# A change to a kernel

A Trainium2 kernel in raw Bass. Each change is traced through the code before it is run; then its result is given, and at the end why.

## The inputs

From the reference program:

~~~python
D_MODEL = 1024
BATCH = 1
SEQ = 2048
DEPTH = 1
CHUNK = 64
Q_BLOCK = 128
EPS = 1e-6
NEG_INF = -1e30
ATT_HEADS = 8
ATT_KV_HEADS = 2
ATT_HEAD_DIM = 64
ATT_Q_WIDTH = ATT_HEADS * ATT_HEAD_DIM
ATT_KV_WIDTH = ATT_KV_HEADS * ATT_HEAD_DIM
IDX_HEADS = 8
IDX_DIM = 32
TOPK_MAX = 256
ROPE_THETA = 500000.0
ROPE_FRACTION = 4
MLSTM_HEADS = 4
MLSTM_HEAD_DIM = 128
MLSTM_WIDTH = MLSTM_HEADS * MLSTM_HEAD_DIM
CONV_WIDTH = 4
N_GROUPS = 4
EXPERTS_PER_GROUP = 8
N_EXPERTS = N_GROUPS * EXPERTS_PER_GROUP
TOP_K_EXPERTS = 2
D_EXPERT = 512
MOE_BLOCK = 128
SPLIT_SIZES = (ATT_Q_WIDTH, ATT_KV_WIDTH, ATT_KV_WIDTH,
               IDX_HEADS * IDX_DIM, IDX_DIM, IDX_HEADS,
               MLSTM_WIDTH, MLSTM_WIDTH, MLSTM_WIDTH, MLSTM_WIDTH,
               MLSTM_HEADS, MLSTM_HEADS,
               D_MODEL, D_MODEL)
D_IN_PROJ = sum(SPLIT_SIZES)
kernel_name = 'hybrid_dsa_mlstm_hmoe_block'
~~~

The reference program's inputs, by name, type and shape:

~~~text
x: float32 [1, 2048, 1024]
positions: int32 [1, 2048]
g_norm_mix: float32 [1, 1024]
w_in: float32 [1, 1024, 5168]
g_q_att: float32 [1, 64]
g_k_att: float32 [1, 64]
w_conv_mlstm: float32 [1, 4, 1024]
b_conv_mlstm: float32 [1, 1024]
b_igate: float32 [1, 4]
b_fgate: float32 [1, 4]
g_norm_mlstm_out: float32 [1, 512]
w_proj_att: float32 [1, 512, 1024]
w_proj_mlstm: float32 [1, 512, 1024]
w_out: float32 [1, 1024, 1024]
g_norm_moe: float32 [1, 1024]
w_router_group: float32 [1, 1024, 4]
b_router_group: float32 [1, 4]
w_router_expert: float32 [1, 1024, 32]
b_router_expert: float32 [1, 32]
w_exp_gate: float32 [1, 32, 1024, 512]
w_exp_up: float32 [1, 32, 1024, 512]
w_exp_down: float32 [1, 32, 512, 1024]
~~~

## The kernel

This version passes the check below. Parts that the changes do not touch are left out, as marked.

~~~python
import math
from contextlib import ExitStack
import concourse.bass as bass
from concourse import mybir
import numpy as np
F32 = mybir.dt.float32
F32R = mybir.dt.float32r
BF16 = mybir.dt.bfloat16
I32 = mybir.dt.int32
U32 = mybir.dt.uint32
ALU = mybir.AluOpType
ACT = mybir.ActivationFunctionType
AX = mybir.AxisListType
P = 128
SEQ, DM = 2048, 1024
NT = SEQ // P
KT = DM // P
NCH = SEQ // 512
EPS = 1e-6
# ... lines 20 to 22 left out
IH, ID = 8, 32
TOPK = 256
CONV = 4
MH, MD = 4, 128
# ... lines 27 to 38 left out
START = 1
PRIMED = 16
USED, LAST, EMPTY = NBLK + 2, NBLK + 3, NBLK + 4
class Steps:
    def __init__(self, eng, sem):
        self.eng, self.sem, self.done, self.at, self.k = eng, sem, 0, 0, 0
    def __call__(self, ins):
        ins.then_inc(self.sem, 1)
        self.k += 1
        self.eng.wait_ge(self.sem, self.at + (self.done + self.k))
    def body(self, at):
        self.at, self.k = at, 0
    def end(self, trips, per):
        assert self.k == per, (self.k, per)
        self.done, self.at, self.k = self.done + trips * per, 0, 0
class Prog:
# ... lines 55 to 65 left out
    def semaphores(self, c, prefix="", from_start=""):
        nc, held, first = self.nc, [], from_start.split()
        def release():
            nc.clear_and_free_semaphores(held)
            nc.all_engine_barrier()
        def sem(name):
            held.append(nc.alloc_semaphore(prefix + name))
            if name in first:
                nc.gpsimd.sem_inc(held[-1], START)
            return held[-1]
        c.callback(release)
        return sem
# ... lines 78 to 83 left out
def identity(nc, pool, tile, sem):
    nc.gpsimd.memset(tile, 0.0).then_inc(sem, 1)
    pool.wait_ge(sem, 1)
    nc.gpsimd.affine_select(out=tile, in_=tile, compare_op=ALU.not_equal, fill=1.0, base=0,
                            pattern=[[-1, P]], channel_multiplier=1).then_inc(sem, 1)
def rope_freqs():
    return [float(np.float32(np.float64(ROPE_THETA) ** (-2.0 * j / 16))) for j in range(8)]
def merge_and_output(pg, LG, BI):
# ... lines 92 to 96 left out
    ORDER = [4, 5, 6, 7, 0, 1, 2, 3]
    LASTM = NGRP * KT - 1
    with ExitStack() as c:
        sb = lambda n, s, d=F32: c.enter_context(nc.sbuf_tensor("o_" + n, s, d))
        sem = pg.semaphores(c, "o_")
# ... lines 102 to 105 left out
        w_hi, w_lo = sb("w_hi", [P, KT, DM], F32R), sb("w_lo", [P, KT, DM], F32R)
# ... lines 107 to 109 left out
        X, XN, XT, SQ = sb("x", [P, 2, DM]), sb("xn", [P, 2, DM]), sb("xT", [P, KT, P]), sb("sq", [P, DM], BF16)
        G, WR = sb("gain", [P, DM]), sb("wr", [P, KT, NR])
        ss, rt, rs = (sb(n, [P, 2]) for n in ("ss", "rt", "rs"))
        eps, IDN = sb("eps", [P, 1]), sb("ident", [P, P])
        pm = c.enter_context(nc.psum_tensor("o_pm", [P, 2, 2, W], F32))
        po = c.enter_context(nc.psum_tensor("o_po", [P, DM], F32))
        pt = c.enter_context(nc.psum_tensor("o_pt", [P, KT // 2, P], F32))
# ... lines 117 to 120 left out
        w_in = [sem(f"w_in{k}") for k in range(2)]
        x_in = [sem(f"x_in{b}") for b in range(2)]
        st1 = [pg.sw_sem(f"x1_stored{b}") for b in range(2)]
        stn = [pg.sw_sem(f"xn_stored{b}") for b in range(2)]
        (consts, setup, sum_in, rec_ok, rec_st, rec_in, n_ok, yh, yl, ph, pl, wh, wl) = (sem(n) for n in (
            "consts", "setup", "sum_in", "rec_ok", "rec_st", "rec_in", "normed", "y_hi_ok", "y_lo_ok", "p_hi_ok", "p_lo_ok", "w_hi_ok", "w_lo_ok"))
# ... lines 127 to 129 left out
        block = c.enter_context(nc.Block())
# ... lines 131 to 208 left out
        def _(pool):
            identity(nc, pool, IDN[:, :], setup)
            nc.gpsimd.memset(eps[:, :], EPS).then_inc(setup, 1)
            for t in range(NT):
                rows, b = slice(t * P, (t + 1) * P), t % 2
                pool.wait_ge(x1_ok, t + 1)
                pool.dma_start(x1_d[rows, :], X[:, b, :]).then_inc(st1[b], 16)
                pool.wait_ge(xn_ok, t + 1)
                pool.dma_start(xn_d[rows, :], XN[:, b, :]).then_inc(stn[b], 16)
            for b in range(2):
                pool.wait_ge(st1[b], 8 * NT)
                pool.wait_ge(stn[b], 8 * NT)
        @block.scalar
        def _(act):
# ... lines 223 to 250 left out
            def squares(t):
                b = t % 2
                act.wait_ge(x1_ok, t + 1)
                if t:
                    act.wait_ge(sq_ok, t)
                if t >= 2:
                    act.wait_ge(rs_ok, t - 1)
                nc.scalar.activation(SQ[:, :], X[:, b, :], ACT.Square, accum_out=ss[:, b:b + 1]).then_inc(sq_ok, 1)
                act.wait_ge(sq_ok, t + 1)
                nc.scalar.activation(rt[:, b:b + 1], ss[:, b:b + 1], ACT.Sqrt, bias=eps[:, :], scale=1.0 / DM).then_inc(rt_ok, 1)
# ... lines 261 to 430 left out
def route_and_experts(pg, LG, BI):
    nc, i = pg.nc, pg.i
    yb_d = pg.dram("slot_out", (SLOTS, DM))
    NR, KH, XBUF, YBUF = NG + NE, DE // P, 8, 4
    NU = KT + KH
    with ExitStack() as c:
        sb = lambda n, s, d=F32: c.enter_context(nc.sbuf_tensor("e_" + n, s, d))
        sem = pg.semaphores(c, "e_", "y_ps ya_ok yv_ok")
        raw = sb("raw", [P, NU, 1024])
        w_hi, w_lo = sb("w_hi", [P, NU, 1024], F32R), sb("w_lo", [P, NU, 1024], F32R)
# ... lines 441 to 444 left out
        h_hi, h_lo = sb("h_hi", [P, KH, P], F32R), sb("h_lo", [P, KH, P], F32R)
# ... lines 446 to 448 left out
        IDN = sb("ident", [P, P])
# ... lines 450 to 455 left out
        X = work
        YG = [raw[:, 2 * b:2 * b + 2, :] for b in range(YBUF)]
        room = work[:, :, :].rearrange("p a b -> p (a b)")
        at = 0
# ... lines 460 to 480 left out
        w_in = [sem(f"w{u}") for u in range(NU)]
        held, z_st = sem("held"), sem("zeros_stored")
        (r_set, own, ex_in, ex_ok, cnt_in, cnt_ps, ef_in, ef_ps, be_ok, hot_ok, blk_ok, row_ok, tab_ps, tab_ok) = (sem("r_" + n) for n in (
            "set", "own", "ex_in", "ex_ok", "cnt_in", "cnt_ps", "ef_in", "ef_ps", "be_ok", "hot_ok", "blk_ok", "row_ok", "tab_ps", "tab_ok"))
# ... lines 485 to 489 left out
        (setup, gh, gl, dh, dl, xt_ps, xh_ok, xl_ok, gu_ps, sg_ok, h_ok, ht_ps, hh_ok, hl_ok, y_ps, ya_ok, yv_ok) = (
            sem(n) for n in ("setup", "gate_up_hi", "gate_up_lo", "down_hi", "down_lo", "xt_ps", "xh_ok", "xl_ok", "gu_ps", "sg_ok", "h_ok", "ht_ps",
                             "hh_ok", "hl_ok", "y_ps", "ya_ok", "yv_ok"))
        ix_ok = sem("ix_ok")
        x_in, y_st = pg.sw_sem("e_x_in"), pg.sw_sem("e_y_st", primed=True)
        block = c.enter_context(nc.Block())
# ... lines 496 to 501 left out
        def _(sp):
# ... lines 503 to 520 left out
            used, end = blocks_in_use(sp)
# ... lines 522 to 547 left out
        def _(pool):
# ... lines 549 to 564 left out
            used, end = blocks_in_use(pool)
# ... lines 566 to 579 left out
            pool.wait_ge(x_in, 16)
            gather(1, 1)
            with pool.Fori(0, NBLK // 2) as t:
                for b in range(2):
                    n = 2 * t + b + 1
                    with pool.If(n < used):
                        pool.wait_ge(x_in, 16 * n + 16)
# ... lines 587 to 591 left out
            pool.wait_ge(x_in, 16 * used + 16)
# ... lines 593 to 603 left out
        def _(pe):
# ... lines 605 to 608 left out
            pe.wait_ge(setup, 2)
# ... lines 610 to 618 left out
            used, end = blocks_in_use(pe)
            def rows_t(n, b):
                pe.wait_ge(x_in, 16 * n + 16)
# ... lines 622 to 625 left out
            def gate_up(n):
                pe.wait_ge(xl_ok, n + 1)
                pe.wait_ge(h_ok, n)
                for k in range(KT):
                    pe.wait_ge(gl, n * KT + (k + 1))
                    for r, (x, w) in enumerate(((x_hi, w_hi), (x_hi, w_lo), (x_lo, w_hi))):
# ... lines 632 to 640 left out
            def down(n):
                pe.wait_ge(hl_ok, n + 1)
                pe.wait_ge(ya_ok, n + START)
                pe.wait_ge(yv_ok, n + START)
                for k in range(KH):
                    pe.wait_ge(dl, n * KH + (k + 1))
                    for r, (h, w) in enumerate(((h_hi, w_hi), (h_hi, w_lo), (h_lo, w_hi))):
# ... lines 648 to 654 left out
            with pe.Fori(0, NBLK // 2) as t:
# ... lines 656 to 662 left out
            hidden_t(end)
            down(end)
        @block.scalar
        def _(act):
# ... lines 667 to 670 left out
            for u in range(EARLY):
                act.wait_ge(w_in[u], 32)
                nc.scalar.copy(w_hi[:, u, :], raw[:, u, :]).then_inc(gh, 1)
            act.wait_ge(hot_ok, 1)
            nc.scalar.activation(in_blk[:, :, 0, :], hot, ACT.Identity, scale=pf[:, :]).then_inc(blk_ok, 1)
            used, end = blocks_in_use(act)
            def rows(n):
                act.wait_ge(xt_ps, n + 1)
                act.wait_ge(gu_ps, n * KT)
                nc.scalar.copy(x_hi[:, :, :], psX[:, :, :]).then_inc(xh_ok, 1)
            def gate_up_weights(n, lo, hi, first=False):
                for u in range(lo, hi):
                    act.wait_ge(w_in[u], 32 * n + 32)
                    if not first:
                        act.wait_ge(gu_ps, (n - 1) * KT + (u + 1))
                    nc.scalar.copy(w_hi[:, u, :], raw[:, u, :]).then_inc(gh, 1)
# ... lines 687 to 690 left out
            def down_operands(n):
                act.wait_ge(ht_ps, n + 1)
                act.wait_ge(y_ps, n + START)
                nc.scalar.copy(h_hi[:, :, :], psH[:, :, :]).then_inc(hh_ok, 1)
                for k in range(KH):
                    act.wait_ge(w_in[KT + k], 16 * n + 16)
                    nc.scalar.copy(w_hi[:, KT + k, :], raw[:, KT + k, :]).then_inc(dh, 1)
            def result(n):
                act.wait_ge(y_ps, n + 1 + START)
                act.wait_ge(y_st, 16 * n + PRIMED)
                nc.scalar.copy(Y[:, 0:512], psY[:, 0:512]).then_inc(ya_ok, 1)
            act.wait_ge(xt_ps, 1)
            nc.scalar.copy(x_hi[:, :, :], psX[:, :, :]).then_inc(xh_ok, 1)
            gate_up_weights(0, EARLY, KT, first=True)
# ... lines 705 to 708 left out
            with act.Fori(1, NBLK) as n:
# ... lines 710 to 716 left out
            down_operands(end)
            result(end)
# ... lines 719 to 723 left out
        @block.vector
        def _(dve):
            s = Steps(dve, own)
# ... lines 727 to 743 left out
            v.tensor_tensor(ge, groups, gm[:, :, :].broadcast_to([P, NT, NG]), ALU.subtract).then_inc(ex_in, 1)
# ... lines 745 to 750 left out
            v.tensor_tensor(df[:, :, :], m2[:, :, :], m1[:, :, :], ALU.subtract).then_inc(ex_in, 1)
# ... lines 752 to 755 left out
            s(v.reciprocal(GA[:, 0, :], dn[:, :, 0]))
# ... lines 757 to 771 left out
            s(v.tensor_scalar(nb[:, :], nb[:, :], MAGIC, None, ALU.subtract))
            s(v.tensor_scalar(nb[:, 0:1], nb[:, 0:1], 1.0, None, ALU.max))
            s(v.tensor_tensor_scan(be[:, :], nb[:, :], nb[:, :], 0.0, ALU.add, ALU.bypass))
            s(v.tensor_tensor(bs[:, 0, :], be[:, :], nb[:, :], ALU.subtract))
            v.tensor_scalar(le[:, :], be[:, :], pf[:, :], 0.0, ALU.is_le, ALU.add, accum_out=ef[:, :]).then_inc(ef_in, 1)
# ... lines 777 to 783 left out
            s(v.tensor_scalar(BLf[:, :, :], BLf[:, :, :], MAGIC, MAGIC, ALU.add, ALU.subtract))
            v.tensor_tensor(hot, BLf[:, :, :].broadcast_to([P, 2 * NT, NBLK]), cf[:, :, 0:NBLK].broadcast_to([P, 2 * NT, NBLK]), ALU.is_equal).then_inc(hot_ok, 1)
            s(v.scalar_tensor_tensor(out=ROWf[:, :, :], in0=BLf[:, :, :], scalar=-float(P), in1=SLf[:, :, :], op0=ALU.mult, op1=ALU.add))
            for k in range(2):
                part = slice(k * NT, (k + 1) * NT)
# ... lines 789 to 801 left out
            for u in range(EARLY):
                dve.wait_ge(gh, u + 1)
                v.tensor_tensor(w_lo[:, u, :], raw[:, u, :], w_hi[:, u, :].bitcast(F32), ALU.subtract).then_inc(gl, 1)
            used, end = blocks_in_use(dve)
            def rows(n):
                dve.wait_ge(xh_ok, n + 1)
                nc.vector.tensor_tensor(x_lo[:, :, :], psX[:, :, :], x_hi[:, :, :].bitcast(F32), ALU.subtract).then_inc(xl_ok, 1)
            def gate_up_weights(n, lo, hi):
                for u in range(lo, hi):
                    dve.wait_ge(gh, n * KT + (u + 1))
                    nc.vector.tensor_tensor(w_lo[:, u, :], raw[:, u, :], w_hi[:, u, :].bitcast(F32), ALU.subtract).then_inc(gl, 1)
# ... lines 813 to 816 left out
            def down_operands(n):
                dve.wait_ge(hh_ok, n + 1)
                nc.vector.tensor_tensor(h_lo[:, :, :], psH[:, :, :], h_hi[:, :, :].bitcast(F32), ALU.subtract).then_inc(hl_ok, 1)
                for k in range(KH):
                    dve.wait_ge(dh, n * KH + (k + 1))
                    nc.vector.tensor_tensor(w_lo[:, KT + k, :], raw[:, KT + k, :], w_hi[:, KT + k, :].bitcast(F32), ALU.subtract).then_inc(dl, 1)
            def result(n):
                dve.wait_ge(y_ps, n + 1 + START)
# ... lines 825 to 832 left out
            with dve.Fori(1, NBLK) as n:
# ... lines 834 to 840 left out
            down_operands(end)
            result(end)
# ... lines 843 to 864 left out
ORDER = (6, 7, 8, 4, 0, 1, 2, 3, 5)
HEAD = len(ORDER)
HUNITS = HEAD * NCH
TAIL = CT - HEAD
UNITS = TAIL * NCH
IDX, KEY, ROPED = 8, 12, 32
def project_head(pg, h_hi, h_lo):
    nc, i = pg.nc, pg.i
    proj = pg.dram("projT", (CT * P, SEQ))
    qh_d, kh_d = pg.dram("q_parts", (2, AH * AD, SEQ)), pg.dram("k_parts", (2, AKV * AD, SEQ))
    iqh_d, ikh_d = pg.dram("iq_parts", (2, IH * ID, SEQ)), pg.dram("ik_parts", (2, ID, SEQ))
# ... lines 876 to 961 stand in the diff
    X, T1, T2, SQ = sb("x", [P, 3, 512]), sb("t1", [P, 2, 512]), sb("t2", [P, 512]), sb("sq", [P, 3, 512])
    HI, LO = sb("hi", [P, 2, 512], F32R), sb("lo", [P, 2, 512], F32R)
    turn_a, turn_i, same = sb("turn_heads", [P, P]), sb("turn_index", [P, P]), sb("same_head", [P, P])
    IWs = sb("iw", [P, NT, IH])
    gains = sb("gains", [P, 2])
    pos_i, pos = sb("pos_i", [P, NT], I32), sb("pos", [P, NT])
    ang, kk, kh, kl, cos, sin = (sb(n, [P, NT, 8]) for n in ("ang", "turns", "turns_h", "turns_l", "cos", "sin"))
    ps = c.enter_context(nc.psum_tensor("a_ps", [P, 4, 512], F32))
    rot = c.enter_context(nc.psum_tensor("a_rot", [P, 2, 512], F32))
    aux = c.enter_context(nc.psum_tensor("a_aux", [P, 2, 512], F32))
    (loads, setup, sin_arg, sin_ok, ce_ok, wh_ok, wl_ok, unit_ok, x_ok, ev_ok, t1_ok, rot_ok, t2_ok, aux_ps, aux_ok, y_ok, hi_ok, lo_ok, own_v, own_p) = (
        sem("a_" + n) for n in ("loads", "setup", "sin_arg", "sin_ok", "expanded_ok", "w_hi_ok", "w_lo_ok", "unit_ok", "x_ok", "unit_out_ok", "t1_ok",
                                "rot_ok", "t2_ok", "aux_ps", "aux_ok", "y_ok", "hi_ok", "lo_ok", "own_v", "own_p"))
    hl_st = [sem(f"a_parts_stored{b}") for b in range(2)]
# ... lines 976 to 986 stand in the diff
    def _(sp):
        def load(m):
            sp.wait_ge(wl_ok, m)
            sp.dma_start(w_raw[:, :, :], w_v[:, :, ORDER[m] * P:(ORDER[m] + 1) * P]).then_inc(w_in, 16)
        def store(u):
            tile, q = ORDER[u // NCH], u % NCH
            if u >= ROPED:
                sp.wait_ge(aux_ok, u + 9)
                sp.dma_start(pg.d["v"][:, 4 * q:4 * q + 4, :, :], T1[:, u % 2, :].rearrange("p (t v d) -> p t v d", v=AKV, d=AD)).then_inc(v_st[u % 2], 16)
                return
            sp.wait_ge(hi_ok, u + 1)
            sp.wait_ge(lo_ok, u + 1)
            for s, part in enumerate((HI, LO)):
                if u < IDX:
                    out = pg.d["iq_parts"][s, (tile - 6) * P:(tile - 5) * P, cols(q)]
                elif u < KEY:
                    out = pg.d["ik_parts"][s, :, cols(q)]
                elif tile == 4:
                    out = pg.d["k_parts"][s, :, cols(q)]
                else:
# ... lines 1007 to 1017 stand in the diff
                sp.dma_start(proj[8 * P:9 * P, cols(u % NCH)], X[:, u % 3, :]).then_inc(x_st[u % NCH], 16)
            if u >= 3:
                store(u - 3)
            if u % NCH == 2 and u // NCH + 2 < HEAD:
                load(u // NCH + 2)
        sp.wait_ge(aux_ok, KEY + 8)
        sp.dma_start(pg.d["iw"], IWs[:, :, :]).then_inc(iw_st, 16)
        for b in range(2):
            sp.wait_ge(hl_st[b], 32 * (ROPED // 2))
        for q in range(NCH):
            sp.wait_ge(x_st[q], 16)
        for b in range(2):
            sp.wait_ge(v_st[b], 32)
        sp.wait_ge(iw_st, 16)
# ... lines 1032 to 1037 stand in the diff
        for tile, d, half in ((turn_i, ID, 4), (turn_a, AD, 8)):
            for h in range(P // d):
                a = tile[:, h * d:h * d + half]
                own(nc.gpsimd.affine_select(out=a, in_=a, compare_op=ALU.not_equal, fill=-1.0, base=-(h * d + half),
                                            pattern=[[-1, half]], channel_multiplier=1))
                a = tile[:, h * d + half:h * d + 2 * half]
                own(nc.gpsimd.affine_select(out=a, in_=a, compare_op=ALU.not_equal, fill=1.0, base=-(h * d),
                                            pattern=[[-1, half]], channel_multiplier=1))
        own(nc.gpsimd.memset(same[0:AD, 0:AD], 1.0))
        nc.gpsimd.memset(same[AD:P, AD:P], 1.0).then_inc(setup, 1)
        for u in range(ROPED):
            pool.wait_ge(x_ok, u + 1)
            pool.wait_ge(aux_ok, 8 if u < KEY else 16)
            if u >= 2:
                pool.wait_ge(lo_ok, u - 1)
# ... lines 1053 to 1069 stand in the diff
                if a >= 2:
                    pe.wait_ge(aux_ok, a - 1)
                for t in range(4):
                    last = nc.tensor.transpose(aux[:, a % 2, t * P:(t + 1) * P], CE[:, a % 2, t, :], ident[:, :])
                last.then_inc(aux_ps, 1)
        def prepare(u):
            pe.wait_ge(x_ok, u + 1)
            if u >= IDX:
                pe.wait_ge(aux_ok, u + 7)
            if u < ROPED:
                if u >= 2:
                    pe.wait_ge(t2_ok, u - 1)
                nc.tensor.matmul(rot[:, u % 2, :], (turn_i if u < KEY else turn_a)[:, :], X[:, u % 3, :], start=True, stop=True).then_inc(rot_ok, 1)
            if KEY <= u < ROPED:
                pe.wait_ge(ev_ok, u + 1)
                nc.tensor.matmul(aux[:, u % 2, :], same[:, :], SQ[:, u % 3, :], start=True, stop=True).then_inc(aux_ps, 1)
            elif u >= IDX:
# ... lines 1087 to 1102 stand in the diff
            act.wait_ge(w_in, 16 * m + 16)
            if m >= 2:
                act.wait_ge(unit_ok, NCH * (m - 1))
            nc.scalar.copy(w_hi[:, m % 2, :, :], w_raw[:, :, :]).then_inc(wh_ok, 1)
        def take(u):
            act.wait_ge(unit_ok, u + 1)
            if u >= 3:
                act.wait_ge(t1_ok, min(u - 2, ROPED))
                act.wait_ge(rot_ok, min(u - 2, ROPED))
                if u - 3 >= IDX:
                    act.wait_ge(aux_ps, u + 6)
                if IDX <= u - 3 < KEY:
                    act.wait_ge(x_st[(u - 3) % NCH], 16)
            if KEY <= u < ROPED:
                g = 1 if u < KEY + NCH else 0
                nc.scalar.activation(X[:, u % 3, :], ps[:, u % 4, :], ACT.Identity, scale=gains[:, g:g + 1]).then_inc(x_ok, 1)
                if u >= KEY + 3:
                    act.wait_ge(y_ok, u - 2)
                nc.scalar.activation(SQ[:, u % 3, :], ps[:, u % 4, :], ACT.Square).then_inc(ev_ok, 1)
            else:
                nc.scalar.copy(X[:, u % 3, :], ps[:, u % 4, :]).then_inc(x_ok, 1)
                act.wait_ge(x_ok, u + 1)
                act.sem_inc(ev_ok, 1)
        def tables(first):
            for a in range(first, first + 8):
                act.wait_ge(aux_ps, a + 1)
                nc.scalar.copy(TAB[:, a // 4, cols(a % 4)], aux[:, a % 2, :]).then_inc(aux_ok, 1)
        def other(u):
            act.wait_ge(aux_ps, u + 9)
            q = u % NCH
            if u < KEY:
                nc.scalar.copy(IWs[:, 4 * q:4 * q + 4, :], aux[:, u % 2, :].rearrange("p (t n) -> p t n", n=P)[:, :, ID:ID + IH]).then_inc(aux_ok, 1)
            elif u < ROPED:
                nc.scalar.activation(SQ[:, u % 3, :], aux[:, u % 2, :], ACT.Sqrt, bias=eps[:, :], scale=1.0 / AD).then_inc(aux_ok, 1)
            else:
                act.wait_ge(lo_ok, min(u - 1, ROPED))
                if u >= ROPED + 2:
                    act.wait_ge(v_st[u % 2], 16)
                nc.scalar.copy(T1[:, u % 2, :], aux[:, u % 2, :]).then_inc(aux_ok, 1)
        def high(u):
            act.wait_ge(y_ok, u + 1)
# ... lines 1144 to 1163 stand in the diff
            if 0 <= u - 3 < ROPED:
                high(u - 3)
    @block.vector
    def _(dve):
        v = nc.vector
        own = Steps(dve, own_v)
        def weights(m):
            dve.wait_ge(wh_ok, m + 1)
            v.tensor_tensor(w_lo[:, m % 2, :, :], w_raw[:, :, :], w_hi[:, m % 2, :, :].bitcast(F32), ALU.subtract).then_inc(wl_ok, 1)
# ... lines 1173 to 1185 left out
        def rope(u):
            q = u % NCH
            dve.wait_ge(rot_ok, u + 1)
            dve.wait_ge(aux_ok, 8 if u < KEY else 16)
            v.tensor_tensor(T2[:, :], rot[:, u % 2, :], TAB[:, angle_table(u) + 1, cols(q)], ALU.mult).then_inc(t2_ok, 1)
# ... lines 1191 to 1194 left out
            else:
                own(v.tensor_tensor(T1[:, u % 2, :], T1[:, u % 2, :], T2[:, :], ALU.add))
                dve.wait_ge(aux_ok, u + 9)
                own(v.reciprocal(SQ[:, u % 3, :], SQ[:, u % 3, :]))
                v.tensor_tensor(T1[:, u % 2, :], T1[:, u % 2, :], SQ[:, u % 3, :], ALU.mult).then_inc(y_ok, 1)
            dve.wait_ge(y_ok, u + 1)
        def low(u):
            dve.wait_ge(hi_ok, u + 1)
# ... lines 1203 to 1209 stand in the diff
        for j, f in enumerate(rope_freqs()):
            last = v.tensor_scalar(ang[:, :, j], pos[:, :], f, None, ALU.mult)
        own(last)
        MAGIC, TURN1, TURN2 = 12582912.0, 6.28125, 2029 / 2.0 ** 20
        TURN3 = float(2 * np.pi - TURN1 - TURN2)
        A, K, KH, KL = ang[:, :, :], kk[:, :, :], kh[:, :, :], kl[:, :, :]
        own(v.tensor_scalar(K, A, 1 / (2 * np.pi), MAGIC, ALU.mult, ALU.add))
        own(v.tensor_scalar(K, K, MAGIC, None, ALU.subtract))
        own(v.tensor_scalar(KH, K, 1 / 2048, MAGIC, ALU.mult, ALU.add))
        own(v.tensor_scalar(KH, KH, MAGIC, 2048.0, ALU.subtract, ALU.mult))
        own(v.tensor_tensor(KL, K, KH, ALU.subtract))
# ... lines 1221 to 1234 stand in the diff
                low(u - 3)
            if u % NCH == 1 and 2 <= u // NCH + 1 < HEAD:
                weights(u // NCH + 1)
            if 0 <= u - LAG < ROPED:
                rope(u - LAG)
# ... lines 1240 to 1271 left out
def tail_and_index(pg, h_hi, h_lo):
# ... lines 1273 to 1275 left out
    with ExitStack() as c:
        sb = lambda n, s, d=F32: c.enter_context(nc.sbuf_tensor("x_" + n, s, d))
        sem = pg.semaphores(c, "x_")
        w_raw = sb("w_raw", [P, KT, P])
        w_hi, w_lo = sb("w_hi", [P, 2, KT, P], F32R), sb("w_lo", [P, 2, KT, P], F32R)
# ... lines 1281 to 1287 left out
        ps = c.enter_context(nc.psum_tensor("x_ps", [P, 4, 512], F32))
        zp = c.enter_context(nc.psum_tensor("x_z", [P, 2, 1024], F32))
        w_in, loads, setup, iw_ok = (sem(n) for n in ("w_in", "loads", "setup", "iw_ok"))
        wh_ok, wl_ok, unit_ok, ev_ok = (sem(n) for n in ("w_hi_ok", "w_lo_ok", "unit_ok", "unit_out_ok"))
# ... lines 1292 to 1301 left out
        w_v = i["w_in"].rearrange("(k p) n -> p k n", p=P)
# ... lines 1303 to 1305 left out
        block = c.enter_context(nc.Block())
        @block.sync
        def _(sp):
            def load(m):
                at, w = cols(m)
                if m:
                    sp.wait_ge(wl_ok, m)
                sp.dma_start(w_raw[:, :, 0:w], w_v[:, :, at:at + w]).then_inc(w_in, 16)
            def store(u):
                at, w = cols(u // NCH)
                sp.wait_ge(ev_ok, u + 1)
                sp.dma_start(proj[at:at + w, (u % NCH) * 512:(u % NCH + 1) * 512], out_t[0:w, u % 2, :]).then_inc(stored[u % 2], 16)
            load(0)
            for k in range(4):
                sp.dma_start(IK[k * ID:(k + 1) * ID, :].bitcast(F32), pg.d["ik_parts"][k % 2]).then_inc(loads, 16)
            sp.dma_start(IW[:, :, :], pg.d["iw"]).then_inc(loads, 16)
            load(1)
            for m in range(TAIL):
                store(NCH * m)
                store(NCH * m + 1)
                if m + 2 < TAIL:
                    load(m + 2)
                store(NCH * m + 2)
                store(NCH * m + 3)
            for b in range(2):
                sp.wait_ge(stored[b], 16 * (UNITS // 2))
        @block.gpsimd
        def _(pool):
            def load(x):
                if x >= 2:
                    pool.wait_ge(z_ok, sum(IH * len(pieces(n)) for n in BLOCKS[:x - 1]))
                src = pg.d["iq_parts"].rearrange("s (h d) n -> s d h n", d=ID)
                for k in range(4):
                    pool.dma_start(IQ[k * ID:(k + 1) * ID, x % 2, :, :].bitcast(F32), src[k // 2, :, :, BLOCKS[x] * P:(BLOCKS[x] + 1) * P]
                                   ).then_inc(iq_in[x % 2], 16)
            def store(x, j):
                n = BLOCKS[x]
                pool.wait_ge(mb_ok, x + 1)
                pool.dma_start(mask_d[n][:, 0:width(n)], MB[j][:, 0:width(n)]).then_inc(mask_st[j], 16)
            load(0)
            load(1)
            nc.gpsimd.memset(neg[:, :], NEG)
            nc.gpsimd.memset(onei[:, :], 1)
            for z in (cnt, need, thr):
                nc.gpsimd.memset(z[:, :], 1.0 if z is thr else 0.0)
            for n in range(31):
                nc.gpsimd.memset(BIT[:, n:n + 1], 1 << (30 - n))
            nc.gpsimd.memset(BIT[:, 31:33], 0).then_inc(setup, 1)
            x = 0
            for g, quad in enumerate(QUADS):
                for k in range(len(quad)):
                    if x + k + 2 < len(BLOCKS):
                        load(x + k + 2)
                for j, _ in quad:
                    store(x, j)
                    x += 1
            for j in range(4):
                pool.wait_ge(mask_st[j], 16 * sum(1 for quad in QUADS for s, _ in quad if s == j))
        @block.tensor
        def _(pe):
            pace, done = Pace(), 0
            def part(k):
                u, kk = k // KT, k % KT
                m, q = u // NCH, u % NCH
                w = cols(m)[1]
                if kk == 0:
                    if q == 0:
                        pe.wait_ge(wl_ok, m + 1)
                    if u >= 4:
                        pe.wait_ge(ev_ok, u - 3)
                for s, (wt, ht) in enumerate(((w_hi, h_hi), (w_hi, h_lo), (w_lo, h_hi))):
                    last = nc.tensor.matmul(ps[0:w, u % 4, :], wt[:, m % 2, kk, 0:w], ht[:, kk, q * 512:(q + 1) * 512],
                                            start=(kk == 0 and s == 0), stop=(kk == KT - 1 and s == 2))
                if kk == KT - 1:
                    last.then_inc(unit_ok, 1)
# ... lines 1381 to 1418 left out
        @block.scalar
        def _(act):
            pace, state = Pace(), [0, 0]
            def weights(m):
                w = cols(m)[1]
                act.wait_ge(w_in, 16 * m + 16)
                if m >= 2:
                    act.wait_ge(unit_ok, NCH * (m - 1))
                nc.scalar.copy(w_hi[:, m % 2, :, 0:w], w_raw[:, :, 0:w]).then_inc(wh_ok, 1)
            def out(u):
                w = cols(u // NCH)[1]
                act.wait_ge(unit_ok, u + 1)
                if u >= 2:
                    act.wait_ge(stored[u % 2], 16 * (u // 2))
                nc.scalar.copy(out_t[0:w, u % 2, :], ps[0:w, u % 4, :]).then_inc(ev_ok, 1)
            def project(due):
                while state[0] < UNITS and KT * (state[0] + 1) + 4 <= due or state[1] < TAIL and 32 * (state[1] - 1) + 6 <= due:
                    if state[1] < TAIL and 32 * (state[1] - 1) + 6 <= due and 32 * (state[1] - 1) + 6 <= KT * (state[0] + 1) + 4:
                        weights(state[1])
# ... lines 1438 to 1447 left out
            weights(0)
            act.wait_ge(wl_ok, 1)
            weights(1)
            state[1] = 2
            act.wait_ge(setup, 1)
            k = x = f = b = e = 0
            for g, quad in enumerate(QUADS):
# ... lines 1455 to 1465 left out
                for j, n in mine:
                    nc.scalar.activation(S[:, j, 0:width(n)], S[:, j, 0:width(n)], ACT.Identity, scale=sg[:, j:j + 1]).then_inc(flip_ok, 1)
                    f += 1
                act.wait_ge(flip_ok, f)
                for r in range(ROUNDS):
                    act.wait_ge(cand_ok, (ROUNDS + 1) * g + r + 1)
                    for j, n in mine:
                        nc.scalar.activation(unused[j][:, 0:width(n)], S[:, j, 0:width(n)], ACT.Sign, bias=cand[:, j:j + 1].bitcast(F32),
                                             accum_out=cnt[:, j:j + 1]).then_inc(act_cnt, 1)
# ... lines 1475 to 1479 left out
                for j, n in mine:
                    nc.scalar.activation(S[:, j, 0:width(n)], S[:, j, 0:width(n)], ACT.Identity, scale=sg[:, j:j + 1]).then_inc(back_ok, 1)
                for j, n in quad:
# ... lines 1483 to 1486 left out
                    nc.scalar.activation(MB[j][:, 0:width(n)], SEL[j][:, 0:width(n)], ACT.Identity, bias=neg[:, :], scale=-NEG).then_inc(mb_ok, 1)
            project(UNITS * KT + 100)
        @block.vector
        def _(dve):
            pace, state = Pace(), [0]
            v = nc.vector
            own = Steps(dve, own_s)
            def weights(m):
                w = cols(m)[1]
                dve.wait_ge(wh_ok, m + 1)
                v.tensor_tensor(w_lo[:, m % 2, :, 0:w], w_raw[:, :, 0:w], w_hi[:, m % 2, :, 0:w].bitcast(F32), ALU.subtract).then_inc(wl_ok, 1)
            def project(due):
                while state[0] < TAIL and 32 * (state[0] - 1) + 14 <= due:
                    weights(state[0])
                    state[0] += 1
            weights(0)
            weights(1)
            state[0] = 2
            dve.wait_ge(setup, 1)
# ... lines 1506 to 1510 left out
            for g, quad in enumerate(QUADS):
                for j, n in quad:
# ... lines 1513 to 1530 left out
                    v.tensor_scalar(G[:, 0:W], S[:, j, 0:W], 0.0, 0.0, ALU.is_ge, ALU.add, accum_out=cnt[:, j:j + 1]).then_inc(own_s, 1)
# ... lines 1532 to 1601 left out
def attend_and_recur(pg):
# ... lines 1603 to 1615 left out
    at_nm, at_st, at = {0: 0}, {}, 1
# ... lines 1617 to 1635 left out
    with ExitStack() as c:
        sb = lambda n, s, d=F32: c.enter_context(nc.sbuf_tensor("t_" + n, s, d))
        sem = pg.semaphores(c, "t_")
# ... lines 1639 to 1643 left out
        idf, idb = sb("ident", [P, P]), sb("ident_b", [P, P], BF16)
        junk = sb("junk", [P, 3, 512], BF16)
        mxp, nmx = sb("max_part", [P, 2, R4, 4]), sb("neg_max", [P, RING, R4])
        PT, OU = sb("probT", [P, 3, 512]), sb("out", [AD + 1, 3, R4, P])
# ... lines 1648 to 1659 left out
        X, MN, WI = sb("m_X", [P, 2, 4, MH, P]), sb("m_MN", [P, 2, MH, P]), sb("m_WI", [P, 2, MH, P])
        DEC, CAUS = sb("m_DEC", [P, MH, NT]), sb("m_caus", [P, P])
        QW, AR, MP, KW, T1, T2, SQ = (sb("m_" + n, [P, MH, P]) for n in ("QW", "AR", "PT", "KW", "T1", "T2", "SQ"))
        VO, CN, N1 = (sb("m_" + n, [P, MH, E1]) for n in ("VO", "CN", "N1"))
        GN, YM = sb("m_gain", [P, MH, MD]), sb("m_Y", [P, 2, MH, P])
        den, rec, ss, ms, rs, nw, sc = (sb("m_" + n, [P, MH]) for n in ("den", "rec", "ss", "ms", "rs", "nw", "sc"))
# ... lines 1666 to 1668 left out
        setup, idf_ok, idb_ok, row_ok = (sem(n) for n in ("setup", "idf_ok", "idb_ok", "row_ok"))
# ... lines 1670 to 1680 left out
        x_in = [sem(f"m_x_in{b}") for b in range(2)]
# ... lines 1682 to 1685 left out
        block = c.enter_context(nc.Block())
# ... lines 1687 to 1691 left out
        def _(sp):
# ... lines 1693 to 1710 left out
            def load_chunk(k):
                b, at = k % 2, slice(k * P, (k + 1) * P)
# ... lines 1713 to 2214 left out
def build(nc, ins, out):
    pg = Prog(nc, ins)
    pg.out = out
    with ExitStack() as c:
        h_hi = c.enter_context(nc.sbuf_tensor("h_hi", [P, KT, SEQ], F32R))
        h_lo = c.enter_context(nc.sbuf_tensor("h_lo", [P, KT, SEQ], F32R))
# ... lines 2221 to 2239 left out
~~~

## The check

Each version is built for the chip and then run in the instruction-level simulator with its race detector on. The run must end, and the outputs must be finite and agree with the reference within bounds. A version can fail by a data race, a semaphore race, a deadlock, NaN or inf, wrong values, a read of memory that it has not written, or a refusal by the build. The simulator fills memory that was never written with NaN and refuses most reads of bytes that still belong to an earlier tile.

## Change 1, to the kernel above

~~~diff
--- before.py
+++ after.py
@@ -876,86 +876,13 @@
     v_d = pg.dram("v", (P, NT, AKV, AD))
     iw_d = pg.dram("iw", (P, NT, IH))
     with ExitStack() as c:
-        sem = pg.semaphores(c, from_start="p1_h p1_lo p1_rt p1_tr")
+        sem = pg.semaphores(c)
         sb0 = lambda n, s, d=F32: c.enter_context(nc.sbuf_tensor(n, s, d))
         w_raw = sb0("w_raw", [P, KT, P])
         w_hi, w_lo = sb0("w_hi", [P, 2, KT, P], F32R), sb0("w_lo", [P, 2, KT, P], F32R)
-        ident = sb0("ident1", [P, P])
-        eps = sb0("eps1", [P, 1])
-        w_in = sem("w_in")
         w_v = i["w_in"].rearrange("(k p) n -> p k n", p=P)
-        consts, ident_ok = sem("p1_consts"), sem("p1_ident")
-        x_loaded = [sem(f"x_loaded{b}") for b in range(2)]
-        sq_done, rt_done, h_done, tr_done, hi_done, lo_done = (sem(n) for n in (
-            "p1_sq", "p1_rt", "p1_h", "p1_tr", "p1_hi", "p1_lo"))
-        v_own = sem("p1_v")
-        with ExitStack() as c1:
-            sb1 = lambda n, s, d=F32: c1.enter_context(nc.sbuf_tensor(n, s, d))
-            x_t = sb1("x_t", [P, 2, DM])
-            h_t = sb1("h_t", [P, 2, DM])
-            junk = sb1("p1_junk", [P, DM])
-            gain = sb1("gain_mix", [P, DM])
-            ss = sb1("p1_ss", [P, 2])
-            rt = sb1("p1_rms", [P, 2])
-            rs = sb1("p1_rstd", [P, 2])
-            pt = c1.enter_context(nc.psum_tensor("p1_pt", [P, 2, KT, P], F32))
-            block = c1.enter_context(nc.Block())
-            @block.sync
-            def _(sp):
-                sp.dma_start(gain[:, :], i["g_norm_mix"].partition_broadcast(P)).then_inc(consts, 16)
-                with sp.Fori(0, NT // 2) as t:
-                    for b in range(2):
-                        sp.wait_ge(h_done, 2 * t + START)
-                        sp.dma_start(x_t[:, b, :], i["x"][bass.ds((2 * t + b) * P, P), :]).then_inc(x_loaded[b], 16)
-                sp.dma_start(w_raw[:, :, :], w_v[:, :, ORDER[0] * P:(ORDER[0] + 1) * P]).then_inc(w_in, 16)
-            @block.gpsimd
-            def _(pool):
-                identity(nc, pool, ident[:, :], ident_ok)
-                nc.gpsimd.memset(eps[:, :], EPS).then_inc(ident_ok, 1)
-            @block.scalar
-            def _(act):
-                act.wait_ge(ident_ok, 3)
-                with act.Fori(0, NT // 2) as t:
-                    for b in range(2):
-                        act.wait_ge(x_loaded[b], 16 * t + 16)
-                        act.wait_ge(rt_done, 2 * t + b + START)
-                        nc.scalar.activation(junk[:, :], x_t[:, b, :], ACT.Square, accum_out=ss[:, b:b + 1]).then_inc(sq_done, 1)
-                        act.wait_ge(sq_done, 2 * t + b + 1)
-                        act.wait_ge(h_done, 2 * t + START)
-                        nc.scalar.activation(rt[:, b:b + 1], ss[:, b:b + 1], ACT.Sqrt, bias=eps[:, :], scale=1.0 / DM).then_inc(rt_done, 1)
-                    for b in range(2):
-                        act.wait_ge(tr_done, 2 * t + b + 1 + START)
-                        nc.scalar.copy(h_hi[:, :, bass.ds((2 * t + b) * P, P)], pt[:, b, :, :]).then_inc(hi_done, 1)
-            @block.vector
-            def _(dve):
-                own = Steps(dve, v_own)
-                dve.wait_ge(consts, 16)
-                with dve.Fori(0, NT // 2) as t:
-                    own.body(t * 2)
-                    for b in range(2):
-                        dve.wait_ge(rt_done, 2 * t + b + 1 + START)
-                        own(nc.vector.reciprocal(rs[:, b:b + 1], rt[:, b:b + 1]))
-                        dve.wait_ge(tr_done, 2 * t + START)
-                        nc.vector.scalar_tensor_tensor(out=h_t[:, b, :], in0=x_t[:, b, :], scalar=rs[:, b:b + 1],
-                                                       in1=gain[:, :], op0=ALU.mult, op1=ALU.mult).then_inc(h_done, 1)
-                    for b in range(2):
-                        dve.wait_ge(hi_done, 2 * t + b + 1)
-                        at = bass.ds((2 * t + b) * P, P)
-                        nc.vector.tensor_tensor(h_lo[:, :, at], pt[:, b, :, :], h_hi[:, :, at].bitcast(F32),
-                                                ALU.subtract).then_inc(lo_done, 1)
-                own.end(NT // 2, 2)
-            @block.tensor
-            def _(pe):
-                pe.wait_ge(ident_ok, 3)
-                with pe.Fori(0, NT // 2) as t:
-                    for b in range(2):
-                        pe.wait_ge(h_done, 2 * t + b + 1 + START)
-                        pe.wait_ge(lo_done, 2 * t + START)
-                        for k in range(KT):
-                            last = nc.tensor.transpose(pt[:, b, k, :], h_t[:, b, k * P:(k + 1) * P], ident[:, :])
-                        last.then_inc(tr_done, 1)
-        head_operands(pg, c, sem, h_hi, h_lo, w_v, w_raw, w_hi, w_lo, w_in, ident, eps)
-def head_operands(pg, c, sem, h_hi, h_lo, w_v, w_raw, w_hi, w_lo, w_in, ident, eps):
+        head_operands(pg, c, sem, h_hi, h_lo, w_v, w_raw, w_hi, w_lo)
+def head_operands(pg, c, sem, h_hi, h_lo, w_v, w_raw, w_hi, w_lo):
     nc, i = pg.nc, pg.i
     sb = lambda n, s, d=F32: c.enter_context(nc.sbuf_tensor("a_" + n, s, d))
     TAB, CE = sb("tables", [P, 4, SEQ]), sb("expanded", [P, 2, 4, P])
@@ -976,11 +903,24 @@
     x_st = [sem(f"a_x_stored{q}") for q in range(NCH)]
     v_st, iw_st = [sem(f"a_v_stored{b}") for b in range(2)], sem("a_iw_stored")
     proj = pg.d["projT"]
+    ident, eps = sb("ident", [P, P]), sb("eps", [P, 1])
+    ss, rt, rs = (IWs[:, 4 * z:4 * z + 4, :].rearrange("p t h -> p (t h)") for z in range(3))
+    XT = 8
+    x_t = TAB[:, :, :].rearrange("p a (b n) -> p (a b) n", n=DM)
+    h_t = [SQ[:, 0:2, :].rearrange("p a n -> p (a n)"), HI[:, :, :].rearrange("p a n -> p (a n)").bitcast(F32)]
+    gain = LO[:, :, :].rearrange("p a n -> p (a n)").bitcast(F32)
+    junk = rot[:, :, :].rearrange("p a n -> p (a n)")
+    w_in, consts, ident_ok = sem("w_in"), sem("p1_consts"), sem("p1_ident")
+    x_in = [sem(f"x_in{b}") for b in range(XT)]
+    sq_done, rt_done, rs_done, h_done, tr_done, hi_done, lo_done = (sem(n) for n in (
+        "p1_sq", "p1_rt", "p1_rs", "p1_h", "p1_tr", "p1_hi", "p1_lo"))
     block = c.enter_context(nc.Block())
     LAG = 2
-    TABLES = 16
+    FILL = 4
     def cols(q):
         return slice(q * 512, (q + 1) * 512)
+    def halves(t):
+        return [(2 * t + z, slice(4 * z, 4 * z + 4)) for z in range(2)]
     def angle_table(u):
         return 0 if u < KEY else 2
     @block.sync
@@ -1007,11 +947,23 @@
                     out = pg.d["q_parts"][s, tile * P:(tile + 1) * P, cols(q)]
                 rows = ID if IDX <= u < KEY else P
                 sp.dma_start(out, part[0:rows, u % 2, :].bitcast(F32)).then_inc(hl_st[u % 2], 16)
+        def tokens(t):
+            if t >= XT:
+                sp.wait_ge(h_done, t - XT + 1)
+            sp.dma_start(x_t[:, t % XT, :], i["x"][t * P:(t + 1) * P, :]).then_inc(x_in[t % XT], 16)
+        for t in range(4):
+            tokens(t)
         sp.dma_start(pos_i[:, :], i["positions"]).then_inc(loads, 16)
         for b in range(2):
             sp.dma_start(gains[b * AD:(b + 1) * AD, 0:1], i["g_q_att"].rearrange("(d o) -> d o", o=1)).then_inc(loads, 16)
             sp.dma_start(gains[b * AD:(b + 1) * AD, 1:2], i["g_k_att"].rearrange("(d o) -> d o", o=1)).then_inc(loads, 16)
+        sp.dma_start(gain, i["g_norm_mix"].partition_broadcast(P)).then_inc(consts, 16)
+        sp.dma_start(w_raw[:, :, :], w_v[:, :, ORDER[0] * P:(ORDER[0] + 1) * P]).then_inc(w_in, 16)
+        for t in range(4, XT):
+            tokens(t)
         load(1)
+        for t in range(XT, NT):
+            tokens(t)
         for u in range(HUNITS + 3):
             if IDX <= u < KEY:
                 sp.wait_ge(x_ok, u + 1)
@@ -1032,6 +984,8 @@
     @block.gpsimd
     def _(pool):
         own = Steps(pool, own_p)
+        identity(nc, pool, ident[:, :], ident_ok)
+        nc.gpsimd.memset(eps[:, :], EPS).then_inc(ident_ok, 1)
         own(nc.gpsimd.memset(turn_a[:, :], 0.0))
         own(nc.gpsimd.memset(turn_i[:, :], 0.0))
         own(nc.gpsimd.memset(same[:, :], 0.0))
@@ -1053,17 +1007,29 @@
             nc.gpsimd.tensor_tensor(T1[:, u % 2, :], X[:, u % 3, :], TAB[:, angle_table(u), cols(u % NCH)], ALU.mult).then_inc(t1_ok, 1)
     @block.tensor
     def _(pe):
-        def unit(u):
+        def unit(u, first=0, end=KT):
             m, q = u // NCH, u % NCH
-            if q == 0:
-                pe.wait_ge(wl_ok, m + 1)
-            if u >= 4:
-                pe.wait_ge(ev_ok, u - 3)
-            for k in range(KT):
+            if first == 0:
+                if q == 0:
+                    pe.wait_ge(wl_ok, m + 1)
+                if u >= 4:
+                    pe.wait_ge(ev_ok, u - 3)
+                else:
+                    pe.wait_ge(lo_done, 8 * u + 8)
+            for k in range(first, end):
                 for s, (wt, ht) in enumerate(((w_hi, h_hi), (w_hi, h_lo), (w_lo, h_hi))):
                     last = nc.tensor.matmul(ps[:, u % 4, :], wt[:, m % 2, k, :], ht[:, k, cols(q)],
                                             start=(k == 0 and s == 0), stop=(k == KT - 1 and s == 2))
-            last.then_inc(unit_ok, 1)
+            if end == KT:
+                last.then_inc(unit_ok, 1)
+        def turned(t):
+            pe.wait_ge(h_done, t + 1)
+            for h, ks in halves(t):
+                if h >= 2:
+                    pe.wait_ge(lo_done, h - 1)
+                for k in range(ks.start, ks.stop):
+                    last = nc.tensor.transpose(aux[:, h % 2, (k % 4) * P:(k % 4 + 1) * P], h_t[t % 2][:, k * P:(k + 1) * P], ident[:, :])
+                last.then_inc(tr_done, 1)
         def tables(first):
             for a in range(first, first + 8):
                 pe.wait_ge(ce_ok, a + 1)
@@ -1087,16 +1053,22 @@
                 for t in range(4):
                     last = nc.tensor.transpose(aux[:, u % 2, t * P:(t + 1) * P], X[:, u % 3, t * P:(t + 1) * P], ident[:, :])
                 last.then_inc(aux_ps, 1)
-        pe.wait_ge(setup, 1)
-        for u in range(HUNITS + LAG):
+        pe.wait_ge(ident_ok, 3)
+        for t in range(NT):
+            turned(t)
+            if t >= 4:
+                unit(t // 4 - 1, 2 * (t % 4), 2 * (t % 4) + 2)
+        for u in range(NCH - 1, HUNITS + LAG):
             if u < HUNITS:
                 unit(u)
-            if u == 1:
+            if u == FILL:
+                pe.wait_ge(setup, 1)
+                pe.wait_ge(lo_done, 2 * NT)
                 tables(0)
-            if u == 3:
+            if u == FILL + 2:
                 tables(8)
-            if u >= LAG:
-                prepare(u - LAG)
+            for x in range(u - LAG + 1) if u == FILL else [u - LAG] if u > FILL else []:
+                prepare(x)
     @block.scalar
     def _(act):
         def weights(m):
@@ -1144,20 +1116,44 @@
             if u >= 2:
                 act.wait_ge(hl_st[u % 2], 32 * (u // 2))
             nc.scalar.copy(HI[:, u % 2, :], T1[:, u % 2, :]).then_inc(hi_ok, 1)
+        def squares(q):
+            for t in range(4 * q, 4 * q + 4):
+                act.wait_ge(x_in[t % XT], 16 * (t // XT + 1))
+                if t:
+                    act.wait_ge(sq_done, t)
+                nc.scalar.activation(junk, x_t[:, t % XT, :], ACT.Square, accum_out=ss[:, t:t + 1]).then_inc(sq_done, 1)
+            act.wait_ge(sq_done, 4 * q + 4)
+            nc.scalar.activation(rt[:, 4 * q:4 * q + 4], ss[:, 4 * q:4 * q + 4], ACT.Sqrt, bias=eps[:, :], scale=1.0 / DM).then_inc(rt_done, 1)
+        def turned(q):
+            for t in range(4 * q, 4 * q + 4):
+                for h, ks in halves(t):
+                    act.wait_ge(tr_done, h + 1)
+                    nc.scalar.copy(h_hi[:, ks, t * P:(t + 1) * P], aux[:, h % 2, :].rearrange("p (k n) -> p k n", n=P)).then_inc(hi_done, 1)
+        act.wait_ge(ident_ok, 3)
+        squares(0)
         weights(0)
-        weights(1)
+        squares(1)
+        turned(0)
         act.wait_ge(sin_arg, 1)
         nc.scalar.activation(sin[:, :, :], ang[:, :, :], ACT.Sin).then_inc(sin_ok, 1)
         nc.scalar.activation(kh[:, :, :], ang[:, :, :], ACT.Sin, scale=0.5).then_inc(sin_ok, 1)
+        squares(2)
+        turned(1)
+        squares(3)
+        take(0)
+        turned(2)
+        weights(1)
+        take(1)
+        turned(3)
+        take(2)
         act.wait_ge(loads, 16 * 5)
-        for u in range(HUNITS + 3):
+        tables(0)
+        for u in range(NCH - 1, HUNITS + 3):
             if u < HUNITS:
                 take(u)
             if u % NCH == 1 and 2 <= u // NCH + 1 < HEAD:
                 weights(u // NCH + 1)
-            if u == 1:
-                tables(0)
-            if u == 3:
+            if u == FILL + 2:
                 tables(8)
             if IDX <= u - LAG < HUNITS:
                 other(u - LAG)
@@ -1203,7 +1199,20 @@
             if u >= 2:
                 dve.wait_ge(hl_st[u % 2], 32 * (u // 2))
             v.tensor_tensor(LO[:, u % 2, :], T1[:, u % 2, :], HI[:, u % 2, :].bitcast(F32), ALU.subtract).then_inc(lo_ok, 1)
-        weights(0)
+        def squares(q):
+            dve.wait_ge(rt_done, q + 1)
+            v.reciprocal(rs[:, 4 * q:4 * q + 4], rt[:, 4 * q:4 * q + 4]).then_inc(rs_done, 1)
+            dve.wait_ge(rs_done, q + 1)
+        def scaled(t):
+            dve.wait_ge(x_in[t % XT], 16 * (t // XT + 1))
+            if t >= 2:
+                dve.wait_ge(tr_done, 2 * t - 2)
+            v.scalar_tensor_tensor(out=h_t[t % 2], in0=x_t[:, t % XT, :], scalar=rs[:, t:t + 1], in1=gain, op0=ALU.mult, op1=ALU.mult).then_inc(h_done, 1)
+        def turned(t):
+            for h, ks in halves(t):
+                dve.wait_ge(hi_done, h + 1)
+                at = slice(t * P, (t + 1) * P)
+                v.tensor_tensor(h_lo[:, ks, at], aux[:, h % 2, :].rearrange("p (k n) -> p k n", n=P), h_hi[:, ks, at].bitcast(F32), ALU.subtract).then_inc(lo_done, 1)
         dve.wait_ge(loads, 16 * 5)
         own(v.tensor_copy(pos[:, :], pos_i[:, :]))
         v.tensor_scalar(gains[:, 0:1], gains[:, 0:1], AD ** -0.5, None, ALU.mult)
@@ -1221,14 +1230,25 @@
         for part, turn in ((KH, TURN1), (KL, TURN1), (KH, TURN2), (KL, TURN2), (K, TURN3)):
             own(v.scalar_tensor_tensor(out=A, in0=part, scalar=-turn, in1=A, op0=ALU.mult, op1=ALU.add))
         v.tensor_scalar(A, A, 3.1415925, -3.1415925, ALU.min, ALU.max).then_inc(sin_arg, 1)
-        weights(1)
+        dve.wait_ge(consts, 16)
+        for t in range(NT):
+            if t % 4 == 0:
+                squares(t // 4)
+            scaled(t)
+            if t == 0:
+                weights(0)
+            if t:
+                turned(t - 1)
+            if t == 12:
+                weights(1)
+        turned(NT - 1)
         dve.wait_ge(sin_ok, 2)
         own(v.tensor_tensor(K, KH, KH, ALU.mult))
         own(v.tensor_scalar(cos[:, :, :], K, -2.0, 1.0, ALU.mult, ALU.add))
         for a in range(8):
             expand(a)
         for u in range(ROPED + 3):
-            if u == 3:
+            if u == FILL + 2:
                 for a in range(8, 16):
                     expand(a)
             if 0 <= u - 3 < ROPED:
~~~

### Trace

1. Hunks, in order.
 - Hunk 1 drops the norm block: its tiles, `pt`, its semaphores and its `Block`. `from_start` goes, and `head_operands` loses three arguments.
 - Hunk 2 adds `ident` and `eps`, and lays `ss, rt, rs` over `IWs`, `x_t` over `TAB`, `h_t` over `SQ` and `HI`, `gain` over `LO`, and `junk` over `rot`. It adds eight `x_in` and the `p1_*` semaphores, and swaps `TABLES` for `FILL = 4`.
 - SP hunk: `tokens(t)`, the gain load, and the first weight load moved in.
 - Pool hunk: identity and eps.
 - PE hunks: partial `unit`, `turned` into `aux`, a later `tables`, and batched `prepare`.
 - ACT hunks: `squares`, `turned`, and `take(0..2)` before the loop.
 - DVE hunks: `squares`, `scaled`, `turned`, moved `weights`, and a later `expand(8..15)`.

2. Shapes and space. `TAB` is 4 x 2048 fp32, which gives 8 slots of 1024, matching `XT = 8`. `SQ[:, 0:2, :]`, `HI`, `LO` and `rot` hold 1024 fp32 each. `IWs` is 16 x 8, so each quarter is 32 wide and t up to 15 fits. `ident` and `eps` only move. The head's tiles do not grow, and `x_t`, `h_t`, `junk` and `gain` need no space of their own. PSUM is `ps` 4 + `rot` 2 + `aux` 2 = 8 banks, as before. Space is settled.

3. Legality of `junk`. An ACT Square writes 1024 fp32 across two PSUM banks, with `accum_out` in SBUF. The Trainium skill's PSUM page lets ScalarE write 4-byte types, and its one-bank limit is stated for a matmul output. Access spanning two banks by ACT already occurs in a read: `psX` has KT*P = 1024 fp32. The skill's ScalarE limit of 4K free elements in PSUM exceeds one bank. The small doubt stays. Successive writes are ordered by `act.wait_ge(sq_done, t)`.

4. x_t slots. Can `tokens(8)` overwrite slot 0 early? SP waits `h_done` 1. `scaled(0)` increments it after `rt_done` 1, which follows `act.wait_ge(sq_done, 4)`. Both readers are done. `tokens(15)` waits `h_done` 8, which is `scaled(7)`. Each `x_in[b]` reaches 16, then 32. The second DMA starts only after both waits on 16 have passed, so no wait is met by mixed increments. The closing line is `sp.wait_ge(h_done, t - XT + 1)`.

5. Statistics. `ss` columns 4q..4q+3 are awaited before the Sqrt. The DVE waits `rt_done` q+1, writes `rs`, and waits `rs_done` q+1 before using it as a scalar. That covers the same-engine read the skill's VectorE page warns about. `eps` is covered by `act.wait_ge(ident_ok, 3)`. The three increments are memset, select, memset.

6. h_t and aux. `scaled(2)` waits `tr_done` 2, meaning both halves of token block 0; `scaled(15)` waits 28, the halves of blocks 0 to 13. PE `turned` at half h waits `lo_done` h-1, i.e. half h-2 in the same bank. The DVE reads after `hi_done`, so ACT and DVE never read one bank together. Half h=31 waits 30. The `k % 4` columns match `ks` of four. Exact.

7. Partial units. t=4..7 runs unit 0 with k = 0-1, 2-3, 4-5, 6-7; t=8..11 unit 1; t=12..15 unit 2. `start` occurs only at k=0,s=0. The interleaved transposes go to `aux` banks, so they clear no bits in `ps`. The first part waits `lo_done` 8u+8, which is four blocks of two halves; unit 3 waits 32. `unit_ok` rises once per unit. `wl_ok` 1 is awaited by unit 0.

8. Is there a cycle in the norm phase?
 - DVE t=0 needs `rt_done` 1 and `wh_ok` 1, both given by ACT `squares(0); weights(0)`.
 - ACT then needs tokens 4-7, which SP issues before `load(1)`.
 - ACT `turned(0)` meets DVE t=1..4. ACT then waits `sin_arg`, issued before the DVE loop.
 - ACT `squares(2)` needs tokens 8-11, thus `h_done` 4. `scaled(3)` at DVE t=3 comes after `turned(1)`, whose hi copies ACT `turned(0)` supplied.
 - `squares(3)` needs `h_done` 8. `scaled(7)` follows `turned(5)`, supplied by ACT `turned(1)`.
 - `take(0)` needs unit 0, finished after PE `turned(7)`, which needs `lo_done` 14 from DVE t=7. The DVE reaches t=8 with `rt_done` 3 met.

9. The second half of that chain. ACT `turned(2)` needs transposes of blocks 8-11, and DVE t=8..11 proceeds with it. ACT `weights(1)` needs `w_in` 32; SP issued it after `wl_ok` 1. `take(1)` needs unit 1, done after PE `turned(11)`, which needs `h_done` 12 and `lo_done` 22, both from DVE t=11. DVE t=12 runs `scaled(12)`, `turned(11)` and `weights(1)` with `wh_ok` 2, all available. ACT `turned(3)` then `take(2)` finish. No cycle appears.

10. Tables. Could ACT write `TAB` over live `x_t`? PE does `pe.wait_ge(lo_done, 2 * NT)` before its transposes. ACT waits `aux_ps`, so every `scaled` and `squares` is over. The same wait frees both aux banks for a=0,1. For a=8, `aux_ok` 7 frees bank 0. The interior of `expand` is left out; it is called after `sin_ok` 2 and the `cos` step, as before.

11. Loop entry. PE u=3: `unit(3)`. u=4: `unit(4)` waits `wl_ok` 2 and `ev_ok` 1 from `take(0)`. Then come tables 0-7 and `prepare(0,1,2)`. `prepare(2)` waits `t2_ok` 1; `rope(0)` needs `rot_ok` 1 and `aux_ok` 8, both given. ACT u=3 `take(3)` needs `t1_ok` 1 and `rot_ok` 1, both supplied. ACT u=5 `take(5)` needs `rot_ok` 3 (given by `prepare(2)`) and `t1_ok` 3, for which pool waits `lo_ok` 1. DVE `low(0)` gives that once `high(0)` ran at ACT u=3. ACT `weights(2)` needs `w_in` 48 from SP u=2, with `wl_ok` 2 met.

12. u = 6. ACT `take(6)` needs `rot_ok` 4 (PE u=5), `t1_ok` 4 (`lo_ok` 2) and `unit_ok` 7 (`ev_ok` 3 was met). Then tables 8-15: the DVE expands them at its own u=6, before `low(3)`, and after `rope(3)`, which needed only `rot_ok` 4. PE runs `unit(6)`, then `tables(8)`. ACT `high(3)` follows with `y_ok` 4 given, and then `low(3)` proceeds. From u=7 the pattern is the old one: `prepare(5)` waits `t2_ok` 4.

13. Return of the aliases. `rot`: `prepare(0)` follows `lo_done` 32, after every Square. `HI`: `high(0)` follows ACT's own `tr_done` 32. `LO`: `low(0)` follows `scaled(15)` on the DVE through `hi_done` 32. `SQ` is written first at u=12, `IWs` from u=8, both later still. The gain DMA is closed by `dve.wait_ge(consts, 16)`.

14. Names and removals. Nothing printed still uses `TABLES`, `p1_v` or the primed counts; `sem` with an empty `from_start` primes nothing, and the new waits carry no `START`. A use of `TABLES` in the left-out `expand` region cannot be excluded, but no printed line shows one. `x_in` adds six semaphores net of the old pair, small against the 256 on the core, of which some are reserved.

15. Weighing. No fault was found. The riskiest new access is ACT writing `TAB` over the token slots, closed by `pe.wait_ge(lo_done, 2 * NT)` before `tables(0)`. The two-bank Square output is the remaining small doubt. The forecast is a run that ends with matching values.

Verdict before the run: it passes the check (chance of passing: 86 in 100).

### Result

The version passed the check. It also gave the right result on a Trainium2 chip.

## Why change 1 passed

A near version deadlocked:

~~~text
DeadlockException: Deadlock detected!
simulate(): machine quiescent with 23 timeline(s) still parked — deadlock:
  Core 0: DVE waits for ACT, ACT waits for SP, SP waits for DVE.
  The program has branches, so an instruction said to be still to come may never run.
  Core 0: DVE is stuck at I-2451 (TensorTens
~~~

From that version to this one (the hunks that bear on the fault; 6 others are left out):

~~~diff
--- before.py
+++ after.py
@@ -906,10 +906,11 @@
     ident, eps = sb("ident", [P, P]), sb("eps", [P, 1])
     ss, rt, rs = (IWs[:, 4 * z:4 * z + 4, :].rearrange("p t h -> p (t h)") for z in range(3))
-    x_t = TAB[:, 2:4, :].rearrange("p a (b n) -> p (a b) n", n=DM)
+    XT = 8
+    x_t = TAB[:, :, :].rearrange("p a (b n) -> p (a b) n", n=DM)
     h_t = [SQ[:, 0:2, :].rearrange("p a n -> p (a n)"), HI[:, :, :].rearrange("p a n -> p (a n)").bitcast(F32)]
     gain = LO[:, :, :].rearrange("p a n -> p (a n)").bitcast(F32)
     junk = rot[:, :, :].rearrange("p a n -> p (a n)")
     w_in, consts, ident_ok = sem("w_in"), sem("p1_consts"), sem("p1_ident")
-    x_in = [sem(f"x_in{b}") for b in range(4)]
+    x_in = [sem(f"x_in{b}") for b in range(XT)]
     sq_done, rt_done, rs_done, h_done, tr_done, hi_done, lo_done = (sem(n) for n in (
         "p1_sq", "p1_rt", "p1_rs", "p1_h", "p1_tr", "p1_hi", "p1_lo"))
@@ -948,7 +949,7 @@
                 sp.dma_start(out, part[0:rows, u % 2, :].bitcast(F32)).then_inc(hl_st[u % 2], 16)
         def tokens(t):
-            if t >= 4:
-                sp.wait_ge(h_done, t - 3)
-            sp.dma_start(x_t[:, t % 4, :], i["x"][t * P:(t + 1) * P, :]).then_inc(x_in[t % 4], 16)
+            if t >= XT:
+                sp.wait_ge(h_done, t - XT + 1)
+            sp.dma_start(x_t[:, t % XT, :], i["x"][t * P:(t + 1) * P, :]).then_inc(x_in[t % XT], 16)
         for t in range(4):
             tokens(t)
@@ -959,7 +960,9 @@
         sp.dma_start(gain, i["g_norm_mix"].partition_broadcast(P)).then_inc(consts, 16)
         sp.dma_start(w_raw[:, :, :], w_v[:, :, ORDER[0] * P:(ORDER[0] + 1) * P]).then_inc(w_in, 16)
-        for t in range(4, NT):
+        for t in range(4, XT):
             tokens(t)
         load(1)
+        for t in range(XT, NT):
+            tokens(t)
         for u in range(HUNITS + 3):
             if IDX <= u < KEY:
@@ -1114,15 +1119,15 @@
         def squares(q):
             for t in range(4 * q, 4 * q + 4):
-                act.wait_ge(x_in[t % 4], 16 * (t // 4 + 1))
+                act.wait_ge(x_in[t % XT], 16 * (t // XT + 1))
                 if t:
                     act.wait_ge(sq_done, t)
-                nc.scalar.activation(junk, x_t[:, t % 4, :], ACT.Square, accum_out=ss[:, t:t + 1]).then_inc(sq_done, 1)
+                nc.scalar.activation(junk, x_t[:, t % XT, :], ACT.Square, accum_out=ss[:, t:t + 1]).then_inc(sq_done, 1)
             act.wait_ge(sq_done, 4 * q + 4)
             nc.scalar.activation(rt[:, 4 * q:4 * q + 4], ss[:, 4 * q:4 * q + 4], ACT.Sqrt, bias=eps[:, :], scale=1.0 / DM).then_inc(rt_done, 1)
         def turned(q):
             for t in range(4 * q, 4 * q + 4):
-                for h, bank, ks in halves(t):
+                for h, ks in halves(t):
                     act.wait_ge(tr_done, h + 1)
-                    nc.scalar.copy(h_hi[:, ks, t * P:(t + 1) * P], ps[:, bank, :].rearrange("p (k n) -> p k n", n=P)).then_inc(hi_done, 1)
+                    nc.scalar.copy(h_hi[:, ks, t * P:(t + 1) * P], aux[:, h % 2, :].rearrange("p (k n) -> p k n", n=P)).then_inc(hi_done, 1)
         act.wait_ge(ident_ok, 3)
         squares(0)
@@ -1200,13 +1205,13 @@
             dve.wait_ge(rs_done, q + 1)
         def scaled(t):
-            dve.wait_ge(x_in[t % 4], 16 * (t // 4 + 1))
+            dve.wait_ge(x_in[t % XT], 16 * (t // XT + 1))
             if t >= 2:
                 dve.wait_ge(tr_done, 2 * t - 2)
-            v.scalar_tensor_tensor(out=h_t[t % 2], in0=x_t[:, t % 4, :], scalar=rs[:, t:t + 1], in1=gain, op0=ALU.mult, op1=ALU.mult).then_inc(h_done, 1)
+            v.scalar_tensor_tensor(out=h_t[t % 2], in0=x_t[:, t % XT, :], scalar=rs[:, t:t + 1], in1=gain, op0=ALU.mult, op1=ALU.mult).then_inc(h_done, 1)
         def turned(t):
-            for h, bank, ks in halves(t):
+            for h, ks in halves(t):
                 dve.wait_ge(hi_done, h + 1)
                 at = slice(t * P, (t + 1) * P)
-                v.tensor_tensor(h_lo[:, ks, at], ps[:, bank, :].rearrange("p (k n) -> p k n", n=P), h_hi[:, ks, at].bitcast(F32), ALU.subtract).then_inc(lo_done, 1)
+                v.tensor_tensor(h_lo[:, ks, at], aux[:, h % 2, :].rearrange("p (k n) -> p k n", n=P), h_hi[:, ks, at].bitcast(F32), ALU.subtract).then_inc(lo_done, 1)
         dve.wait_ge(loads, 16 * 5)
         own(v.tensor_copy(pos[:, :], pos_i[:, :]))
~~~

The tightest place is the token ring. ACT runs `squares(1)`, which needs tokens 4 to 7, before its `turned(0)`. DVE runs `scaled(1)` and then `turned(0)`, which waits `hi_done` 1 from that ACT `turned(0)`. DVE therefore stops with `h_done` at 2 until ACT has all of tokens 4 to 7.

Here `XT = 8` and `if t >= XT:` let SP issue tokens 4 to 7 with no wait on `h_done`, and they stand before `load(1)`. ACT finishes `squares(1)`, reaches `turned(0)` and frees DVE. Later, `tokens(11)` needs only `h_done` 4 and `tokens(15)` needs 8; both are reached, since ACT runs `turned(0)` before `squares(2)` and `turned(1)` before `squares(3)`.

The near version had four slots and `sp.wait_ge(h_done, t - 3)`, so `tokens(6)` needed `h_done` 3. DVE waited on ACT, ACT at its third Square of `squares(1)` on `x_in[2]` 32, and SP on DVE. That is the message's three-engine circle, and DVE's stuck tensor op is likely the `h_lo` subtraction. The message is cut off and names no semaphore.

The rule comes from the code: a ring's refill may not wait for progress that itself needs that refill.

The trace in hindsight. The forecast was right. Step 8 decided it, with the wait in step 4: tokens 4 to 7 come before `load(1)` and carry no `h_done` wait, so `squares(1)` can finish. Step 15 ranked the `TAB` overwrite as riskiest; the near run shows ring depth was.

One step has false words. Step 12 says `rope(3)` "needed only `rot_ok` 4"; `rope` also waits `aux_ok` 8, which `tables(0)` had already met.

Step 3 leaned on the shape of `psX`, whose declaration is left out. The removed copy of `pt[:, b, :, :]` read 1024 fp32 and shows the same thing in print. The result settles step 3's doubt about a two-bank Square output, in the simulator and on the chip. It also settles the left-out `expand` region of steps 10 and 14.

To carry over. When a prefetch ring replaces a simple loop, find each consumer that needs a whole batch before it does the work that lets slots be released, and check that the ring lets that batch load first.
